# A change to a kernel

A Trainium2 kernel in raw Bass. Each change is traced through the code before it is run; then its result is given, and at the end why.

## The inputs

From the reference program:

~~~python
D_MODEL = 1024
BATCH = 1
SEQ = 256
DEPTH = 2
CTX_LEN = 256
GRID_W = 64
N_MOD = 6
CONV_DIM = 512
CONV_K = 31
MLA_HEADS = 8
Q_LORA = 384
KV_LORA = 256
QK_NOPE = 64
QK_ROPE = 32
V_HEAD = 64
QK_HEAD = QK_NOPE + QK_ROPE
AXIS_PAIRS = QK_ROPE // 4
ROPE_THETA = 10000.0
SOFTMAX_SCALE = 1.0 / math.sqrt(QK_HEAD)
Q_BLOCK = 128
GMLP_DIM = 512
GMLP_GROUPS = 8
GMLP_GROUP_DIM = GMLP_DIM // GMLP_GROUPS
CHUNK = 128
N_BRANCH = 3
COL_Q = 2 * CONV_DIM
COL_KV = COL_Q + Q_LORA
COL_KR = COL_KV + KV_LORA
COL_GM = COL_KR + QK_ROPE
COL_GATE = COL_GM + 2 * GMLP_DIM
IN_DIM = COL_GATE + N_BRANCH * D_MODEL
D_FF = 2816
N_EXPERTS = 8
TOP_K = 2
D_FF_EXPERT = 3584
MOE_BLOCK = 128
N_DENSE_LAYERS = (DEPTH + 1) // 2
N_MOE_LAYERS = DEPTH // 2
RMS_EPS = 1e-6
LN_EPS = 1e-5
kernel_name = "hybrid_conv_mla_gmlp_moe_dit"
~~~

The reference program's inputs, by name, type and shape:

~~~text
x: float32 [1, 256, 1024]
c: float32 [1, 1024]
ctx: float32 [1, 256, 1024]
c_ctx: float32 [1024]
w_mod: float32 [2, 1024, 6144]
b_mod: float32 [2, 6144]
norm_g: float32 [2, 4, 1024]
w_in: float32 [2, 1024, 5792]
b_gate: float32 [2, 3072]
conv_dw: float32 [2, 31, 512]
conv_db: float32 [2, 512]
conv_ln_g: float32 [2, 512]
conv_ln_b: float32 [2, 512]
w_conv_out: float32 [2, 512, 1024]
q_norm_g: float32 [2, 384]
w_uq: float32 [2, 384, 768]
kv_norm_g: float32 [2, 256]
w_ukv: float32 [2, 256, 1024]
w_attn_out: float32 [2, 512, 1024]
gmlp_ln_g: float32 [2, 512]
gmlp_ln_b: float32 [2, 512]
w_spatial: float32 [2, 8, 128, 128]
b_spatial: float32 [2, 8, 128]
w_gmlp_out: float32 [2, 512, 1024]
w_out: float32 [2, 1024, 1024]
ffn_w13: float32 [1, 1024, 5632]
ffn_w2: float32 [1, 2816, 1024]
router_w: float32 [1, 1024, 8]
moe_w13: float32 [1, 8, 1024, 7168]
moe_w2: float32 [1, 8, 3584, 1024]
~~~

## The kernel

This version passes the check below. Parts that the changes do not touch are left out, as marked.

~~~python
from contextlib import ExitStack
import numpy as np
import concourse.bass as bass
from concourse import mybir
F32 = mybir.dt.float32
F32R = mybir.dt.float32r
I32 = mybir.dt.int32
U32 = mybir.dt.uint32
ACT = mybir.ActivationFunctionType
ALU = mybir.AluOpType
AX = mybir.AxisListType
P = 128
D = 1024
KD = D // P
LAT = 256
TOK = 512
LAYERS = 2
# ... lines 18 to 31 left out
CH = 1024
# ... lines 33 to 63 left out
def parts_of(kind):
    return {"a": 2, "g": 2, "w2": 1}.get(kind, 0)
# ... lines 66 to 70 left out
ECH = KD // 2 * HN
EN = 6 * NB
EN_LAST = len(LAST_CHUNKS)
ERAW = 6
ESPLIT = 6
BLOCKS_MIN, BLOCKS_MAX = 4, 11
BLOCKS = BLOCKS_MAX + 1
RC = 468
VECS = 6
# ... lines 80 to 85 stand in the diff
    chunks, accs = [], []
    for L in range(LAYERS):
        for t in (("cg", L, 0), ("ca", L, 0), ("cg", L, 1), ("ca", L, 1), ("kv0", L), ("kv1", L), ("kr", L),
                  ("q0", L), ("q1", L), ("q2", L), ("cg", L, 2), ("ca", L, 2), ("cg", L, 3), ("ca", L, 3)):
            chunks.append(t)
            accs.append(t)
        chunks.append(("uk", L))
        accs += [("uk", L, j) for j in range(4)]
        for j in range(4):
# ... lines 95 to 114 left out
        if L == 0:
            k0 = 0
            for g, n in enumerate(FF_GROUPS):
                for k in range(k0, k0 + n):
                    for s in ("fa", "fg"):
                        chunks.append((s, k))
                        accs.append((s, k))
                for f in range(8):
                    chunks.append(("f2", g, f))
                    accs.append(("f2", g, f))
                k0 += n
    parts = [a for a in accs if (a[0] in ("uk", "uv") and a[2] < 3) or (a[0] == "uq" and a[3] == 0)
             or (a[0] == "br" and a[3] == 0)]
# ... lines 128 to 133 stand in the diff
    return (c - EFIRST) % EN
class Counts:
    def __init__(self):
        self.n = {}
    def next(self, s, k=1):
        self.n[s] = self.n.get(s, 0) + k
        return self.n[s]
def build(nc, A, out):
    with ExitStack() as ctx:
# ... lines 143 to 152 left out
        par = [place(f"par{L}", [P, NPAR], F32) for L in range(LAYERS)]
# ... lines 154 to 197 left out
        mod_s = ([place(f"mod_s{i}", [P, CH], F32, u0 + 4096 * i) for i in range(13)]
                 + [place(f"mod_s{i}", [P, CH], F32, w0 + 16384 + 4096 * (i - 13)) for i in range(13, MOD_START)])
        mod_b = [place(f"mod_b{i}", [P, CH], F32, u0 + 20480 + 4096 * i) for i in range(MOD_B)]
# ... lines 201 to 203 left out
        mod_a = [place(f"mod_a{i}", [P, CH], F32, w) for i, w in enumerate((u0, u0 + 4096, w1 + 37888))]
# ... lines 205 to 277 left out
        before = place("before", [P, 17], F32)
# ... lines 279 to 286 left out
        S = place("S", [P, 2, SLOTS], F32, wsT_at)
# ... lines 288 to 293 left out
        ps = [ctx.enter_context(nc.psum_tensor(f"bank{i}", [P, 512], F32)) for i in range(8)]
        acc_bank = ps[0:2]
        STAT, MISC = ps[2], ps[3]
        sc_bank = ps[4:6]
# ... lines 298 to 308 left out
        chunk_used = sem("chunk_used")
# ... lines 310 to 315 left out
        mods_landed = [sem(f"mods_landed{i}") for i in range(MOD_START)]
        moda_landed = [sem(f"moda_landed{i}") for i in range(MOD_A)]
        modb_landed = [sem(f"modb_landed{i}") for i in range(MOD_B)]
        mod_used = sem("mod_used")
        mod_taken = sem("mod_taken")
        modcol_done = sem("modcol_done")
        mod_rows = sem("mod_rows")
# ... lines 323 to 380 left out
        sct_done = sem("sct_done")
        mt_psum = sem("mt_psum")
        fin_ready = sem("fin_ready")
        out_landed = sem("out_landed")
        def p_(L, name, i=0, n=1):
            c = PCOL[name] + i
            return par[L][:, c:c + n]
        def streams(n):
            return [(0, LAT, 0)] + ([(LAT, TOK, 1)] if n == TOK else [])
# ... lines 390 to 398 stand in the diff
            return len(UNITS[L]) // 4
        def query_pair(L, s):
            j, r = divmod(s + 3, pair_units(L))
            if s == 0:
                return 0
            return j if r == 0 and 1 <= j < 4 else None
        def output_pair(L, s):
            j, r = divmod(s - 3, pair_units(L))
            return j - 1 if r == 0 and 1 <= j <= 4 else None
# ... lines 408 to 417 left out
        def _(sp):
            sp.dma_start(cs32[:], A["cvec"]).then_inc(c_landed, 16)
            sp.dma_start(sel8[:], A["sel8"]).then_inc(c_landed, 16)
            sp.dma_start(hres[:], A["xT"]).then_inc(xt_landed, 16)
            sp.dma_start(ones[:], A["ones"]).then_inc(ones_landed, 16)
            for i in range(MOD_START):
                sp.dma_start(mod_s[i][:], A["mod"][i]).then_inc(mods_landed[i], 16)
                if i == KD:
                    for L in range(LAYERS):
                        sp.dma_start(par[L][:], A["par"][L]).then_inc(par_landed, 16)
# ... lines 428 to 430 left out
            def fetch_first(i):
                fetch(A["moe"][0:1], stored(i + (EFIRST if i < EPRE else -EPRE)), i)
            total = len(CHUNK)
            for c in range(total):
                for i in range(3):
                    if c == CHUNK[("out", 1, 2 * i + 2)]:
                        sp.wait_ge(chunk_used, CHUNK[("gate", 1, 7, 2)] + 1)
# ... lines 438 to 440 left out
                sp.dma_start(raw[c % RAW][:], A["dense"][c]).then_inc(raw_landed[c % RAW], 16)
                if c == RAW - 1:
                    sp.dma_start(ident[:], A["ident"]).then_inc(const_landed, 16)
                    sp.dma_start(rope[:], A["rope"]).then_inc(const_landed, 16)
                for L in range(LAYERS):
                    if c == CHUNK[("gv", L, 2)]:
                        sp.wait_ge(sc_ready, sum(len(UNITS[i]) for i in range(L + 1)))
                        sp.dma_start(wsT[:], A["wsT"][L]).then_inc(layer_landed, 16)
                        sp.dma_start(bsp[:], A["bsp"][L]).then_inc(layer_landed, 16)
            fetch_first(3)
            sp.wait_ge(chunk_used, total)
            sp.dma_start(iota[:], A["iota"]).then_inc(const_landed, 16)
            sp.dma_start(rc[:], A["rc"]).then_inc(const_landed, 16)
            sp.dma_start(rw[:], A["rw"]).then_inc(const_landed, 16)
# ... lines 455 to 461 left out
            with sp.Fori(0, n_last) as it:
                this = sp.value_load(ids_i[0:1, bass.ds(it, 1)], min_val=0, max_val=EXPERTS - 1)
                following = sp.value_load(ids_i[0:1, bass.ds(it + 1, 1)], min_val=0, max_val=EXPERTS - 1)
                for c in range(EN):
# ... lines 466 to 468 left out
                    fetch(A["moe"][bass.ds(following if of_next else this, 1)], stored(m), EPRE + m)
            this = sp.value_load(ids_i[0:1, bass.ds(n_last, 1)], min_val=0, max_val=EXPERTS - 1)
            for m in range(ERAW, EN_LAST):
                sp.wait_ge(e_lo, n_last * EN + (EPRE + m - ERAW + 1))
                fetch(A["moe"][bass.ds(this, 1)], stored(ECHUNKS.index(LAST_CHUNKS[m])), EPRE + m)
            sp.wait_ge(e_lo, n_last * EN + (EPRE + EN_LAST))
            for half in range(2):
                sp.wait_ge(fin_ready, KD // 2 * (half + 1))
                ks = slice(KD // 2 * half, KD // 2 * (half + 1))
                sp.dma_start(out[:, ks, :], hres[:, ks, 0:LAT]).then_inc(out_landed, 16)
# ... lines 479 to 494 stand in the diff
            pool.memset(yl[:].bitcast(F32), 0.0).then_inc(y_lo, 1)
        @block.tensor
        def _(pe):
            n = Counts()
            def mm3(dst, wh, wl, xh, xl, first, last):
                pe.matmul(dst, wh, xh, start=first, stop=False, skip_group_check=True)
                pe.matmul(dst, wh, xl, start=False, stop=False, skip_group_check=True)
                return pe.matmul(dst, wl, xh, start=False, stop=last, skip_group_check=True)
            def weights(key):
# ... lines 504 to 511 left out
            def column_tile(key, xh, xl, nk, ntok, off=0, acc=None, wait_x=None, signal=chunk_used):
# ... lines 513 to 521 left out
            def column_pair(keys, xh, xl, wait_x, ntok):
                ws = [weights(key) for key in keys]
                bs = [bank(key) for key in keys]
                for k in range(KD):
                    pe.wait_ge(x_lo, wait_x[k])
                    cols = slice(k * P, (k + 1) * P)
                    for (wh, wl), b in zip(ws, bs):
                        mm = mm3(b[:, 0:ntok], wh[:, cols], wl[:, cols], xh[:, k, 0:ntok], xl[:, k, 0:ntok],
                                 k == 0, k == KD - 1)
                        if k == KD - 1:
                            mm.then_inc(chunk_used, 1)
            def stat_bank():
                if n.n.get(sumsq_psum):
                    pe.wait_ge(std_ready, n.n[sumsq_psum])
            def add_squares(x, ntok, first, last):
                w = ntok // 4
                for j in range(4):
                    mm = pe.matmul(STAT[32 * j:32 * j + 32, 0:w], ones[:, 0:32], x[:, j * w:(j + 1) * w],
# ... lines 540 to 548 left out
            def sum_squares(nk, src, ntok, quarters=False):
# ... lines 550 to 557 left out
                for k in range(nk):
                    pe.wait_ge(sq_ready, n.next(sq_ready))
                    mm = pe.matmul(STAT[:, 0:ntok], ones[:], src(k), start=(k == 0), stop=(k == nk - 1))
                mm.then_inc(sumsq_psum, 1)
                n.next(sumsq_psum)
            mod_next = [0]
            def mod_chunk():
                i = mod_next[0]
                mod_next[0] += 1
                v, k = i // KD, i % KD
# ... lines 568 to 581 stand in the diff
                                   start=(k == 0), stop=(k == KD - 1), skip_group_check=True)
                mm.then_inc(mod_used, 1)
            def turn_rows(v):
                pe.wait_ge(mod_rows, v + 1)
                for h in range(2):
                    c0 = MOD_COL + 16 * (v % VECS) + 8 * h
                    mm = pe.matmul(column_bank(v)[:, c0:c0 + 8], modrow[v % 2][:, h * P:(h + 1) * P], sel8[:],
                                   start=True, stop=True, skip_group_check=True)
                mm.then_inc(modcol_done, 1)
            pe.wait_ge(c_ready, 2)
            xl_seen = 0
            for L in range(LAYERS):
                nq = live(L)
                if L == 0:
                    for v in range(2):
# ... lines 597 to 600 left out
                        if v == 0:
                            pe.wait_ge(ones_landed, 16)
                            sum_squares(KD, lambda k: t16[:, k, :], TOK, quarters=True)
                            turn_rows(0)
                    turn_rows(1)
                else:
                    for k in range(KD):
                        mod_chunk()
                        if k == KD // 2:
                            spread_roots(TOK)
                    stat_bank()
                    for k in range(KD):
                        pe.wait_ge(sq_ready, n.next(sq_ready))
                        mm = add_squares(t16[:, k, :], TOK, k == 0, k == KD - 1)
                        if k == KD - 1:
                            mm.then_inc(sumsq_psum, 1)
# ... lines 617 to 624 stand in the diff
                column_tile(("cg", L, 1), ah, al, KD, nq)
                column_tile(("ca", L, 1), ah, al, KD, nq)
                for t in ("kv0", "kv1", "kr"):
                    column_tile((t, L), ah, al, KD, TOK)
                for t in ("q0", "q1", "q2"):
                    column_tile((t, L), ah, al, KD, nq)
                column_tile(("cg", L, 2), ah, al, KD, nq)
                sum_squares(2, lambda k: sq5[:, k, :], TOK)
                column_tile(("ca", L, 2), ah, al, KD, nq)
# ... lines 634 to 639 left out
                for j in range(4):
# ... lines 641 to 644 left out
                    mm.then_inc(chunk_used if j == 3 else part, 1)
                units = UNITS[L]
                def queries(j):
                    wh, wl = weights(("uq", L, j))
                    for hh_ in range(2):
# ... lines 650 to 654 left out
                        mm.then_inc(chunk_used if hh_ else part, 1)
                def scores(u):
                    j, h, t = units[u]
# ... lines 658 to 663 left out
                    lo, hi = keys_of(t)
                    pe.matmul(sc_bank[u % 2][:, 0:hi - lo], qT_of(j)[:, h, t * P:(t + 1) * P],
                              kT[:, 2 * j + h, lo:hi], start=True, stop=True).then_inc(sc_ready, 1)
                def turn(u):
                    lo, hi = keys_of(units[u][2])
# ... lines 669 to 671 left out
                    for i in range((hi - lo) // P):
                        mm = pe.transpose(TB[:, i * P:(i + 1) * P], pr[:, u % 2, i * P:(i + 1) * P], ident[:])
                    mm.then_inc(pt_psum, 1)
                def values(u):
                    j, h, t = units[u]
                    lo, hi = keys_of(t)
                    nk = (hi - lo) // P
# ... lines 679 to 683 left out
                    for i in range(nk):
                        mm = pe.matmul(o_bank[u % 2][:, 0:VH], pT[:, u % 2, i * P:(i + 1) * P],
                                       V[:, lo // P + i, (2 * j + h) * VH:(2 * j + h + 1) * VH],
# ... lines 687 to 697 left out
                for t in range(4):
# ... lines 699 to 703 left out
                    mm.then_inc(chunk_used if t == 3 else part, 1)
                stat_bank()
                if L == 0:
                    pe.wait_ge(const_landed, 16 * n_const)
                for s in range(len(units) + 4):
                    if s < len(units):
                        scores(s)
                    if 2 <= s <= len(units) + 1:
                        turn(s - 2)
                    if output_pair(L, s) is not None:
                        outputs(output_pair(L, s))
                    if 3 <= s <= len(units) + 2:
# ... lines 716 to 724 stand in the diff
                for i in range(4):
# ... lines 726 to 733 stand in the diff
                        mm.then_inc(mean_psum, 1)
                    if i == 1:
                        sum_squares(4, lambda k: sq4[:, k, 0:nq], nq)
                stat_bank()
                for k in range(4):
                    pe.wait_ge(conv_sum, 4 * L + k + 1)
                    mm = pe.matmul(STAT[:, 0:nq], ones[:], cacc[:, k, 0:nq], start=(k == 0), stop=(k == 3))
                mm.then_inc(mean_psum, 1)
                for c in range(nq // P):
# ... lines 743 to 751 left out
                for i in range(4):
                    if L or i >= 2:
                        pe.wait_ge(sp_done, 4 * L + i - 1)
                    for c in range(nq // P):
                        for g in range(2):
                            mm = pe.matmul(sc_bank[i % 2][64 * g:64 * g + 64, c * P:(c + 1) * P],
# ... lines 758 to 783 left out
                if L == 0:
                    for k in range(KD):
                        mod_chunk()
                        if k == KD // 2:
                            spread_roots(TOK)
                    stat_bank()
                    for k in range(KD):
                        pe.wait_ge(sq_ready, n.next(sq_ready))
                        mm = add_squares(t16[:, k, :], TOK, k == 0, k == KD - 1)
                        if k == KD - 1:
                            mm.then_inc(sumsq_psum, 1)
# ... lines 795 to 802 stand in the diff
                    spread_roots(nq)
                if L == 0:
                    xw = [xl_seen + k + 1 for k in range(KD)]
                    xl_seen += KD
                    k0 = 0
                    for g, ng in enumerate(FF_GROUPS):
                        for k in range(k0, k0 + ng):
                            if k == 0:
                                column_pair((("fa", 0), ("fg", 0)), ah, al, xw, TOK)
# ... lines 812 to 821 stand in the diff
                            column_tile(("f2", g, f), hh, hl, ng, TOK, wait_x=xw2 if f == 0 else None)
                            if g == 2 and f == 1:
                                stat_bank()
                            if g == 2 and f >= 1:
                                pe.wait_ge(sq_ready, n.next(sq_ready))
                                add_squares(fh[:, (f - 1) % 2, :], TOK, f == 1, False).then_inc(ysq_used, 1)
                        k0 += ng
                    pe.wait_ge(sq_ready, n.next(sq_ready))
                    add_squares(fh[:, 1, :], TOK, False, True).then_inc(sumsq_psum, 1)
                    n.next(sumsq_psum)
            pe.wait_ge(const_landed, 16 * (n_const + 3))
            for k in range(KD):
                pe.wait_ge(ft_in, k + 1)
                mm = pe.matmul(MISC[0:8, 0:LAT], rw[:, k, :], fT[:, k, :], start=(k == 0), stop=(k == KD - 1),
                               skip_group_check=True)
            mm.then_inc(log_psum, 1)
            for t in range(2):
                for half in range(2):
# ... lines 840 to 844 left out
                    if (t, half) == (0, 0):
                        pe.wait_ge(lgt_ready, 1)
                        for u in range(2):
                            mm = pe.matmul(MISC[:, LAT + 8 * u:LAT + 8 * u + 8], lgT[:, u * P:(u + 1) * P],
# ... lines 849 to 852 left out
            pe.matmul(STAT[:, 0:8], U[:], mask[:, 0, :], start=True, stop=True, skip_group_check=True)
            pe.matmul(STAT[:, 8:16], ones[:], mask[:, 0, :], start=True, stop=False, skip_group_check=True)
            pe.matmul(STAT[:, 8:16], U[:], mask[:, 1, :], start=False, stop=True, skip_group_check=True)
            pe.matmul(STAT[:, 16:24], ones[:], mask[:, 0, :], start=True, stop=False, skip_group_check=True)
            pe.matmul(STAT[:, 16:24], ones[:], mask[:, 1, :], start=False, stop=True,
# ... lines 858 to 879 left out
            def turn_slots():
                for t in range(2):
                    mm = pe.transpose(MISC[:, t * P:(t + 1) * P], S[:, t, :], ident[:])
# ... lines 883 to 903 left out
            def iteration(it, steps):
                c = EPRE
                for kind, q, half in steps:
# ... lines 907 to 910 left out
                    elif kind == "gather":
# ... lines 912 to 914 left out
                    elif kind == "turn":
# ... lines 916 to 919 left out
                    elif kind == "w2":
                        if half == 0:
                            pe.wait_ge(hT_lo, it * NB + (q + 1))
                        elif q == 0:
# ... lines 924 to 926 left out
                        for k in range(KQ):
                            cols = slice(k * 512, (k + 1) * 512)
                            mm = mm3((STAT, MISC)[half][:], hTh[:, k, :], hTl[:, k, :], wh[:, cols], wl[:, cols],
# ... lines 930 to 951 left out
        def _(act):
            n = Counts()
            hi_done = [0]
            def round_to(c_last):
                while hi_done[0] <= min(c_last, len(CHUNK) - 1):
                    c = hi_done[0]
                    act.wait_ge(raw_landed[c % RAW], 16 * (c // RAW + 1))
                    if c >= SPLIT:
                        act.wait_ge(chunk_used, c - SPLIT + 1)
# ... lines 961 to 965 left out
            def await_acc(key, chunk=None):
                round_to(CHUNK[chunk or key] + 2)
                act.wait_ge(chunk_used, CHUNK[chunk or key] + 1)
# ... lines 969 to 973 left out
            def root_quarters(ntok):
                w = ntok // 4
                act.wait_ge(sumsq_psum, n.next(sumsq_psum))
                nc.scalar.activation(std[:, 0:w], STAT[:, 0:w], ACT.Sqrt, bias=eps[:, 0:1], scale=1.0 / D
                                     ).then_inc(std_ready, 1)
            def root(ntok, inv_n, which):
                act.wait_ge(sumsq_psum, n.next(sumsq_psum))
                nc.scalar.activation(std[:, 0:ntok], STAT[:, 0:ntok], ACT.Sqrt, bias=eps[:, which:which + 1],
                                     scale=inv_n).then_inc(std_ready, 1)
            def affine_hi(which, ntok, dst, chunks_at=()):
                for k in range(KD):
                    if k in chunks_at:
                        round_to(hi_done[0])
                    for lo, hi, s in streams(ntok):
                        act.wait_ge(norm_t, n.next(norm_t))
                        nc.scalar.activation(dst[:, k, lo:hi], t16[:, k, lo:hi], ACT.Identity,
# ... lines 990 to 995 left out
            def round_e(it, c):
                act.wait_ge(raw_e[c % ERAW], (it * (EN // ERAW) + (c // ERAW + 1)) * 16)
                if not (isinstance(it, int) and c < ESPLIT):
                    act.wait_ge(e_used, it * EN + (c - ESPLIT + 1))
                nc.scalar.copy(ehi[c % ESPLIT][:], eraw[c % ERAW][:]).then_inc(e_hi, 1)
            def copy_rows(v):
                act.wait_ge(mod_used, KD * (v + 1))
                if v >= 2:
                    act.wait_ge(modcol_done, v - 1)
                nc.scalar.copy(modrow[v % 2][:], mod_bank(v)).then_inc(mod_rows, 1)
# ... lines 1006 to 1008 left out
            for L in range(LAYERS):
                nq = live(L)
                if L == 0:
                    act.wait_ge(xt_landed, 16)
                    pre_squares(False)
                    copy_rows(0)
                    root_quarters(TOK)
                    copy_rows(1)
                    act.wait_ge(par_landed, 32)
                    round_to(0)
                    affine_hi(0, TOK, ah, (1, 6))
# ... lines 1020 to 1027 stand in the diff
                    nc.scalar.copy(c32[:, t, 0:ntok], b[:, 0:ntok]).then_inc(free, 1)
                    act.wait_ge(free, ACC[(name, L)] // 2 + 1)
                    nc.scalar.activation(sq5[:, t, 0:ntok], c32[:, t, 0:ntok], ACT.Square).then_inc(sq_ready, 1)
                def conv_gate(i):
                    b, free = await_acc(("cg", L, i))
                    if i >= 2:
                        taken(act, ("ca", L, i - 2))
                    nc.scalar.activation(csig[:, i % 2, 0:nq], b[:, 0:nq], ACT.Sigmoid).then_inc(free, 1)
                    round_to(CHUNK[("ca", L, i)] + 2)
                conv_gate(0)
# ... lines 1038 to 1064 left out
                units = UNITS[L]
# ... lines 1066 to 1070 left out
                        key = ("uq", L, j, hh_)
                        b, free = (await_acc if hh_ else await_part)(key, ("uq", L, j))
                        if nq == TOK:
                            nc.scalar.copy(qT_of(j)[64:96, hh_, LAT:TOK], b[64:96, LAT:TOK])
                        nc.scalar.copy(qT_of(j)[0:64, hh_, 0:nq], b[0:64, 0:nq]).then_inc(sig_ready, 1)
                taken(act, ("ca", L, 3))
                take_queries(0)
                for t in range(4):
                    key = ("uv", L, t)
# ... lines 1080 to 1087 stand in the diff
                        act.wait_ge(pt_psum, base_u + u + 1)
                        if base_u + u >= 2:
                            act.wait_ge(o_psum, base_u + u - 1)
                        nc.scalar.copy(pT[:, u % 2, 0:hi - lo], TB[:, 0:hi - lo]).then_inc(pt_ready, 1)
                    if s < len(units):
                        lo, hi = keys_of(units[s][2])
                        act.wait_ge(negmax_ready, base_u + s + 1)
                        if base_u + s >= 2:
                            act.wait_ge(pt_psum, base_u + s - 1)
                        nc.scalar.activation(pr[:, s % 2, 0:hi - lo], sc_bank[s % 2][:, 0:hi - lo], ACT.Exp,
# ... lines 1098 to 1102 left out
                    if 3 <= s <= len(units) + 2:
                        u = s - 3
                        j, h, t = units[u]
# ... lines 1106 to 1164 left out
                    if f >= 2:
                        act.wait_ge(ysq_used, n.next(ysq_used))
                    nc.scalar.activation(ysq[:, f % 2, 0:nq], y16[:, f, 0:nq], ACT.Square).then_inc(sq_ready, 1)
                n.next(ysq_used, 1)
                root_quarters(nq)
                if L:
                    round_e(0, 0)
                for k in range(KD):
                    act.wait_ge(res_ready, n.next(res_ready))
# ... lines 1174 to 1181 stand in the diff
                        for i in range(ng):
                            k = k0 + i
                            b, free = await_acc(("fa", k))
                            if k >= 2:
                                taken(act, ("fg", k - 2))
                            nc.scalar.activation(fsil[:, k % 2, :], b[:], ACT.Silu).then_inc(free, 1)
# ... lines 1188 to 1195 stand in the diff
                                act.wait_ge(free, ACC[("f2", g, f)] // 2 + 1)
                                if f >= 2:
                                    act.wait_ge(ysq_used, n.next(ysq_used))
                                nc.scalar.activation(fh[:, f % 2, :], y16[:, f, :], ACT.Square).then_inc(sq_ready, 1)
                        k0 += ng
                    n.next(ysq_used, 1)
                    root_quarters(TOK)
            round_e(0, 1)
            for k in range(KD):
# ... lines 1205 to 1208 left out
            nc.scalar.copy(lgT[:], MISC[0:8, 0:LAT]).then_inc(lgt_ready, 1)
# ... lines 1210 to 1219 left out
            def copy_slots(k):
                act.wait_ge(st_psum, k)
                nc.scalar.copy(STr[:], MISC[:, 0:2 * P].rearrange("p (t s) -> p t s", t=2)).then_inc(st_ready, 1)
# ... lines 1223 to 1244 left out
            def iteration(it, steps):
                c = EPRE
                for kind, q, half in steps:
                    if (kind, half) == ("scatter", 1):
                        copy_slots(it + 2)
                    elif kind == "turn":
                        act.wait_ge(hT_psum, it * NB + (q + 1))
                        nc.scalar.copy(hTh[:], ps[4][:].rearrange("p (k s) -> p k s", k=KQ)).then_inc(hT_hi, 1)
                    elif kind == "w2":
                        round_next(it, c + ESPLIT, steps)
                        if q == NB - 1:
                            act.wait_ge(e_used, it * EN + (c + 1))
                            act.wait_ge(sct_psum, it * 4 + 4)
                            nc.scalar.copy(yh[:, half * 512:half * 512 + 512], (STAT, MISC)[half][:]
                                           ).then_inc(y_hi, 1)
                    elif kind in ("a", "g"):
# ... lines 1261 to 1279 left out
        def _(dve):
# ... lines 1281 to 1293 left out
            def await_acc(key, chunk=None):
                rest_to(CHUNK[chunk or key] + 2)
                dve.wait_ge(chunk_used, CHUNK[chunk or key] + 1)
# ... lines 1297 to 1311 left out
            def modulated(which, ntok, dst_h, dst_l, chunks_at=()):
                sts = streams(ntok)
                for k in range(KD + 1):
                    if k in chunks_at:
                        rest_to(lo_done[0])
                    if k < KD:
                        for lo, hi, s in sts:
                            dve.scalar_tensor_tensor(t16[:, k, lo:hi], hres[:, k, lo:hi],
                                                     modc[:, 2 * which, s, k:k + 1], RB[:, lo:hi],
                                                     ALU.mult, ALU.mult).then_inc(norm_t, 1)
                    if k and dst_l is not None:
                        for i, (lo, hi, s) in enumerate(sts):
                            dve.wait_ge(x_hi, n.next(x_hi))
                            ins = dve.scalar_tensor_tensor(
                                dst_l[:, k - 1, lo:hi], t16[:, k - 1, lo:hi],
                                modT[:, s, 24 * which + k - 1:24 * which + k],
                                dst_h[:, k - 1, lo:hi].bitcast(F32), ALU.add, ALU.subtract)
                            if i == len(sts) - 1:
                                ins.then_inc(x_lo, 1)
            def residual(which, ntok, y):
                for k in range(KD):
                    chain(dve.tensor_tensor(y[:, k, 0:ntok], y[:, k, 0:ntok], RB[:, 0:ntok], ALU.mult))
                    sts = streams(ntok)
                    for i, (lo, hi, s) in enumerate(sts):
                        ins = dve.scalar_tensor_tensor(hres[:, k, lo:hi], y[:, k, lo:hi],
                                                       modc[:, 2 * which + 1, s, k:k + 1], hres[:, k, lo:hi],
# ... lines 1338 to 1340 left out
            def taps(count):
                for _ in range(count):
# ... lines 1343 to 1346 left out
                    if t + 1 < TAPS:
                        taps_left.insert(0, [L, i, t + 1])
                    ns = live(L) // LAT
                    src = up[:, i, 0:ns, t:t + LAT]
                    acc = cacc[:, i, 0:ns * LAT].rearrange("p (s t) -> p s t", s=ns)
                    w = p_(L, "conv_dw", TAPS * i + t)
                    if t == 0:
                        ins = dve.tensor_scalar(acc, src, w, p_(L, "conv_db", i), ALU.mult, ALU.add)
                    else:
# ... lines 1356 to 1363 stand in the diff
                                            ALU.add)
                ins.then_inc(mod_taken, 1)
                dve.wait_ge(mod_taken, n.next(mod_taken))
                for s in range(2):
                    for w in range(2):
                        scale, gate = slice(24 * w + 8, 24 * w + 16), slice(24 * w + 16, 24 * w + 24)
                        if lo <= scale.start < hi:
                            chain(dve.scalar_tensor_tensor(modc[:, 2 * w, s, :], modT[:, s, scale], 1.0,
                                                           p_(L, "norm_g", 16 * w, 8), ALU.add, ALU.mult))
                        if lo <= gate.start < hi:
                            chain(dve.tensor_tensor(modc[:, 2 * w + 1, s, :], modT[:, s, gate],
                                                    p_(L, "norm_g", 16 * w + 8, 8), ALU.mult))
            chain(dve.memset(eps[:, 0:1], RMS_EPS))
            chain(dve.memset(eps[:, 1:2], LN_EPS))
            dve.memset(cst[:], 0.0).then_inc(c_ready, 1)
            for L in range(LAYERS):
                nq = live(L)
                invert_quarters(TOK)
                if L == 0:
                    dve.wait_ge(par_landed, 32)
                    modulation(0, 0, 16)
# ... lines 1385 to 1391 stand in the diff
                    b, free = await_acc(("ca", L, i))
                    taken(dve, ("cg", L, i))
                    ns = nq // LAT
                    dve.tensor_tensor(up[:, i, 0:ns, PAD:PAD + LAT],
                                      b[:, 0:nq].rearrange("p (s t) -> p s t", s=ns),
                                      csig[:, i % 2, 0:nq].rearrange("p (s t) -> p s t", s=ns),
                                      ALU.mult).then_inc(free, 1)
                    taken(dve, ("ca", L, i))
                    taps_left.append([L, i, 0])
# ... lines 1401 to 1439 left out
                units = UNITS[L]
# ... lines 1441 to 1454 left out
                for s in range(len(units) + 4):
                    if s < len(units):
                        lo, hi = keys_of(units[s][2])
                        i = s % 2
                        dve.wait_ge(sc_ready, base_u + s + 1)
                        chain(dve.tensor_reduce(rowmax[:, i:i + 1], sc_bank[i][:, 0:hi - lo], AX.X, ALU.max))
                        dve.tensor_scalar(negmax[:, i:i + 1], rowmax[:, i:i + 1], -SCALE, None,
                                          ALU.mult).then_inc(negmax_ready, 1)
                    if 1 <= s <= len(units):
                        u = s - 1
                        dve.wait_ge(exp_ready, base_u + u + 1)
                        if base_u + u >= 4:
                            dve.wait_ge(o_ready, base_u + u - 3)
                        dve.reciprocal(rinv[:, u % 4:u % 4 + 1], rsum[:, u % 2:u % 2 + 1]).then_inc(rinv_ready, 1)
                    taps(TAPS_UNIT[L])
                    out_j = output_pair(L, s)
                    if out_j is not None:
                        dve.wait_ge(x_hi, n.next(x_hi))
                        a = ACC[("ot", L, out_j)]
                        dve.tensor_tensor(ol[:, out_j, 0:nq], acc_bank[a % 2][:, 0:nq],
# ... lines 1475 to 1482 stand in the diff
                def centre(x):
                    chain(dve.tensor_scalar(rstd[:, 0:nq], STAT[:, 0:nq], 1.0 / CONV, None, ALU.mult))
                    for i in range(4):
                        dve.tensor_tensor(x[:, i, 0:nq], x[:, i, 0:nq], rstd[:, 0:nq], ALU.subtract).then_inc(sub_ready, 1)
                    dve.wait_ge(sub_ready, n.next(sub_ready, 4))
                rest_to(CHUNK[("gu", L, 0)] + 2)
                taps(TAPS_GV)
                dve.wait_ge(mean_psum, 2 * L + 1)
                centre(vT)
# ... lines 1492 to 1503 left out
                for i in range(4):
                    dve.wait_ge(sp_psum, 4 * L + i + 1)
                    nch = nq // P
                    chain(dve.tensor_tensor(
                        msum[:, i % 2, 0:nq].rearrange("p (c t) -> p c t", c=nch),
                        sc_bank[i % 2][:, 0:nq].rearrange("p (c t) -> p c t", c=nch),
# ... lines 1510 to 1534 left out
                                              ALU.mult).then_inc(free, 1)
                        dve.wait_ge(free, ACC[key] // 2 + 1)
                    chain(dve.tensor_tensor(m0, m0, gsig[:, 1, 0:nq], ALU.add))
                    dve.tensor_tensor(m0, m0, gsig[:, 2, 0:nq], ALU.add).then_inc(norm_t, 1)
                    lo_of(ml[:, f, 0:nq], m0, mh[:, f, 0:nq])
                for f in range(8):
                    rest_to(CHUNK[("out", L, f)] + 2)
                invert_quarters(nq)
                residual(0, nq, y16)
# ... lines 1544 to 1550 stand in the diff
                            k = k0 + i
                            rest_to(CHUNK[("fa", k)] + 2)
                            b, free = await_acc(("fg", k))
                            taken(dve, ("fa", k))
                            dve.tensor_tensor(fh[:, k % 2, :], b[:], fsil[:, k % 2, :], ALU.mult).then_inc(free, 1)
                            taken(dve, ("fg", k))
                            lo_of(hl[:, i, :], fh[:, k % 2, :], hh[:, i, :])
                        for f in range(8):
                            b, free = await_acc(("f2", g, f))
                            if g == 0:
                                dve.tensor_copy(y16[:, f, :], b[:]).then_inc(free, 1)
# ... lines 1562 to 1567 stand in the diff
                else:
                    modulated(1, LAT, None, None)
            dve.wait_ge(const_landed, 16 * (n_const + 3))
            def rest_e(it, c):
                dve.wait_ge(e_hi, it * EN + (c + 1))
                dve.tensor_tensor(elo[c % ESPLIT][:], eraw[c % ERAW][:], ehi[c % ESPLIT][:].bitcast(F32),
                                  ALU.subtract).then_inc(e_lo, 1)
            def rest_gathered(k):
                for half in range(2):
# ... lines 1577 to 1591 left out
            for t in range(2):
                lg = MISC[:, LAT + 8 * t:LAT + 8 * t + 8]
# ... lines 1594 to 1603 left out
            chain(dve.scalar_tensor_tensor(rr[:], STAT[:, 0:16].rearrange("p (t e) -> p t e", t=2), 1.0, mask[:],
# ... lines 1605 to 1611 left out
            chain(dve.tensor_tensor(valid[:], STAT[:, 16:24].rearrange("p (o e) -> p o e", o=1).broadcast_to([P, 2, 8]),
# ... lines 1613 to 1666 left out
            def iteration(it, steps):
                c = EPRE
                for kind, q, half in steps:
# ... lines 1670 to 1674 left out
                    elif kind == "turn":
# ... lines 1676 to 1678 left out
                    elif kind == "w2":
                        rest_next(it, c + ESPLIT, steps)
                        if q == NB - 1:
                            dve.wait_ge(y_hi, it * 2 + (half + 1))
                            cols = slice(half * 512, half * 512 + 512)
                            dve.tensor_tensor(yl[:, cols], (STAT, MISC)[half][:], yh[:, cols].bitcast(F32),
                                              ALU.subtract).then_inc(y_lo, 1)
                    elif kind in ("a", "g"):
# ... lines 1687 to 1720 left out
def dense_chunk(a, key):
    kind, L = key[0], key[1]
# ... lines 1723 to 1748 left out
    if kind in ("fa", "fg"):
        c = key[1] * P + (FF if kind == "fg" else 0)
# ... lines 1751 to 1771 left out
def kernel(**inputs):
# ... lines 1773 to 1776 left out
    arrays = {
        "xT": tok.T.reshape(KD, P, TOK).transpose(1, 0, 2),
        "cvec": np.stack([a["c"][0], a["c_ctx"]], axis=1).reshape(KD, P, 2).transpose(1, 0, 2),
        "par": np.stack([np.concatenate(
            [a[name][L].reshape(TAPS, 4, P).transpose(2, 1, 0).reshape(P, 4 * TAPS) if name == "conv_dw"
             else a[name][L].reshape(-1, P).T for name, _ in PARAMS], axis=1) for L in range(LAYERS)]),
# ... lines 1783 to 1790 left out
        "mod": a["w_mod"].reshape(LAYERS, KD, P, VECS, 2, 4, P).transpose(0, 3, 1, 2, 5, 4, 6).reshape(-1, P, CH),
        "rope": rotations(),
        "wsT": a["w_spatial"].transpose(0, 3, 1, 2),
        "bsp": np.repeat(a["b_spatial"].reshape(LAYERS, 4, 2, 1, P), 64, axis=3).reshape(
            LAYERS, 4, P, P).transpose(0, 2, 1, 3),
# ... lines 1796 to 1801 left out
    A = {k: nc.dram_tensor(f"in_{k}", v.shape, F32, kind="ExternalInput").ap() for k, v in arrays.items()}
    out = nc.dram_tensor("out_h", (P, KD, LAT), F32, kind="ExternalOutput").ap()
    build(nc, A, out)
    r = run_bass_kernel_spmd(nc, [{f"in_{k}": v for k, v in arrays.items()}], core_ids=[0])
    return r.results[0]["out_h"].transpose(2, 1, 0).reshape(1, LAT, D)
~~~

## The check

Each version is built for the chip and then run in the instruction-level simulator with its race detector on. The run must end, and the outputs must be finite and agree with the reference within bounds. A version can fail by a data race, a semaphore race, a deadlock, NaN or inf, wrong values, a read of memory that it has not written, or a refusal by the build. The simulator fills memory that was never written with NaN and refuses most reads of bytes that still belong to an earlier tile. The race detector takes semaphore waits and drains, with what follows from them, as order. Queue order serves between TensorE's matmuls and transposes, except in the row-tile case below; on another engine it does not order a compute instruction's write after an earlier compute instruction's read, whatever the distance. It also counts as data races, when nothing orders them, two engines on one PSUM bank and 32-partition quadrant, reads included; two matmuls from different row tiles of one tiling mode into one bank and quadrant; and two Pool instructions in which different Q7 cores both read or both write the same 16 partitions, the cores being counted from each operand's start partition. A wait on an engine's compute instruction covers its earlier compute instructions. Most reads of SBUF or PSUM bytes last written under another tensor's name are refused, padding included.

## Change 1, to the kernel above

~~~diff
--- before.py
+++ after.py
@@ -80,6 +80,9 @@
 MOD_START = 2 * KD
 MOD_A = 3
 MOD_B = 8
+MOD_ATT = ((2, 3, 4), (10, 11))
+MOD_ATT_1 = VECS * LAYERS - len(MOD_ATT[1])
+MOD_GAP = MOD_ATT[0][-1] + 1
 MODS = [(L, g, k) for L in range(LAYERS) for g in range(VECS) for k in range(KD)]
 MOD_COL = 256
 def plan():
@@ -128,6 +131,7 @@
     return ({c: i for i, c in enumerate(chunks)}, {a: i for i, a in enumerate(accs)},
             {a: i for i, a in enumerate(parts)})
 CHUNK, ACC, PART = plan()
+FIRST_1 = min((c for c in CHUNK if c[1] == 1 and isinstance(c[0], str) and c[0] not in ("fa", "fg", "f2")), key=CHUNK.get)
 XLO_0 = 8 + 5 + 4 + 4 + 8 + 8 + FF_TILES
 SQ_ALL = 2 * (KD + 5 + 4 + 4 + KD + KD) + KD
 def stored(c):
@@ -390,9 +394,11 @@
         def live(L):
             return TOK if L < LAYERS - 1 else LAT
         def mod_bank(v):
-            return (STAT if 2 <= v < VECS else sc_bank[v % 2])[:, 0:256]
+            return (STAT if v in MOD_ATT[0] + MOD_ATT[1] else sc_bank[v % 2])[:, 0:256]
         def column_bank(v):
-            return STAT if 2 <= v < VECS else MISC
+            return STAT if v in MOD_ATT[0] + MOD_ATT[1] else MISC
+        def att_slot(i):
+            return i - MOD_START if i < MOD_GAP * KD else i - MOD_ATT_1 * KD + len(MOD_ATT[0]) * KD
         UNITS = {L: [(j, h, t) for j in range(4) for h in range(2) for t in range(live(L) // P)]
                  for L in range(LAYERS)}
         def pair_units(L):
@@ -479,16 +485,22 @@
             sp.wait_ge(out_landed, 32)
         @block.gpsimd
         def _(pool):
-            for i in range((VECS - 2) * KD):
-                pool.wait_ge(mod_used, MOD_START + max(i - MOD_A + 1, 0))
-                pool.dma_start(mod_a[i % MOD_A][:], A["mod"][MOD_START + i]).then_inc(moda_landed[i % MOD_A], 16)
+            def fetch_att(i):
+                pool.dma_start(mod_a[att_slot(i) % MOD_A][:], A["mod"][i]).then_inc(moda_landed[att_slot(i) % MOD_A], 16)
+            for i in range(MOD_START, MOD_GAP * KD):
+                pool.wait_ge(mod_used, max(i - MOD_A + 1, MOD_START))
+                fetch_att(i)
             pool.wait_ge(chunk_used, CHUNK[("brg", 0, 7)] + 1)
-            for i in range(VECS * KD):
+            for i in range((MOD_ATT_1 - MOD_GAP) * KD):
                 if i == MOD_B - 1:
                     pool.wait_ge(chunk_used, CHUNK[("out", 0, 0)] + 1)
                 if i >= MOD_B:
-                    pool.wait_ge(mod_used, VECS * KD + i - MOD_B + 1)
-                pool.dma_start(mod_b[i % MOD_B][:], A["mod"][VECS * KD + i]).then_inc(modb_landed[i % MOD_B], 16)
+                    pool.wait_ge(mod_used, MOD_GAP * KD + i - MOD_B + 1)
+                pool.dma_start(mod_b[i % MOD_B][:], A["mod"][MOD_GAP * KD + i]).then_inc(modb_landed[i % MOD_B], 16)
+            pool.wait_ge(chunk_used, CHUNK[FIRST_1] + 1)
+            for i in range(MOD_ATT_1 * KD, LAYERS * VECS * KD):
+                pool.wait_ge(mod_used, max(i - MOD_A + 1, MOD_ATT_1 * KD))
+                fetch_att(i)
             pool.wait_ge(chunk_used, len(CHUNK))
             pool.memset(macc[:], 0.0)
             pool.memset(yh[:].bitcast(F32), 0.0)
@@ -568,14 +580,14 @@
                 if i < MOD_START:
                     pe.wait_ge(mods_landed[i], 16)
                     w = mod_s[i]
-                elif i < VECS * KD:
-                    pe.wait_ge(moda_landed[(i - MOD_START) % MOD_A], 16 * ((i - MOD_START) // MOD_A + 1))
-                    w = mod_a[(i - MOD_START) % MOD_A]
+                elif v in MOD_ATT[0] + MOD_ATT[1]:
+                    pe.wait_ge(moda_landed[att_slot(i) % MOD_A], 16 * (att_slot(i) // MOD_A + 1))
+                    w = mod_a[att_slot(i) % MOD_A]
                 else:
-                    pe.wait_ge(modb_landed[(i - VECS * KD) % MOD_B], 16 * ((i - VECS * KD) // MOD_B + 1))
-                    w = mod_b[(i - VECS * KD) % MOD_B]
+                    pe.wait_ge(modb_landed[(i - MOD_GAP * KD) % MOD_B], 16 * ((i - MOD_GAP * KD) // MOD_B + 1))
+                    w = mod_b[(i - MOD_GAP * KD) % MOD_B]
                 if k == 0 and v >= 2:
-                    pe.wait_ge(mod_rows, v if v < VECS else v - 1)
+                    pe.wait_ge(mod_rows, v if v in MOD_ATT[0] + MOD_ATT[1] else v - 1)
                 b = mod_bank(v)
                 for j in range(4):
                     mm = pe.matmul(b[32 * j:32 * j + 32, :], cst[:, k, :], w[:, 256 * j:256 * j + 256],
@@ -617,8 +629,8 @@
                         mod_chunk()
                     n.next(sumsq_psum)
                     spread_roots(TOK)
-                    turn_rows(2 * VECS - 2)
-                    turn_rows(2 * VECS - 1)
+                    turn_rows(MOD_ATT_1 - 2)
+                    turn_rows(MOD_ATT_1 - 1)
                 xw = [xl_seen + k + 1 for k in range(KD)]
                 xl_seen += KD
                 column_pair((("cg", L, 0), ("ca", L, 0)), ah, al, xw, nq)
@@ -716,9 +728,9 @@
                         values(s - 3)
                     if s and query_pair(L, s) is not None:
                         queries(query_pair(L, s))
-                    if L == 0 and s >= KD and s % KD == 0 and s <= len(units):
-                        turn_rows(1 + s // KD)
-                    if L == 0 and s < (VECS - 2) * KD:
+                    if s and s % KD == 0 and s // KD <= len(MOD_ATT[L]):
+                        turn_rows(MOD_ATT[L][s // KD - 1])
+                    if s < len(MOD_ATT[L]) * KD:
                         mod_chunk()
                 for i in range(4):
                     column_tile(("gv", L, i), ah, al, KD, nq)
@@ -726,8 +738,7 @@
                     column_tile(("gu", L, i), ah, al, KD, nq)
                     if i == 0:
                         stat_bank()
-                        if L == 0:
-                            pe.wait_ge(mod_taken, 2)
+                        pe.wait_ge(mod_taken, (2, 6)[L])
                         taken(pe, ("gv", L, 3))
                         for k in range(4):
                             mm = pe.matmul(STAT[:, 0:nq], ones[:], vT[:, k, 0:nq], start=(k == 0), stop=(k == 3))
@@ -795,8 +806,8 @@
                         mod_chunk()
                     n.next(sumsq_psum)
                     spread_roots(TOK)
-                    turn_rows(VECS)
-                    turn_rows(VECS + 1)
+                    turn_rows(MOD_GAP)
+                    turn_rows(MOD_GAP + 1)
                 else:
                     spread_roots(nq)
                     sum_squares(KD, lambda k: t16[:, k, 0:nq], nq, quarters=True)
@@ -812,10 +823,10 @@
                             else:
                                 column_tile(("fa", k), ah, al, KD, TOK)
                                 column_tile(("fg", k), ah, al, KD, TOK)
-                            if k < 2 * KD:
+                            if k < KD:
                                 mod_chunk()
-                            if k in (KD + 2, 2 * KD + 2):
-                                turn_rows(VECS + 1 + k // KD)
+                            if k == KD + 2:
+                                turn_rows(MOD_GAP + 2)
                         xw2 = [xl_seen + i + 1 for i in range(ng)]
                         xl_seen += ng
                         for f in range(8):
@@ -1020,8 +1031,8 @@
                 else:
                     pre_squares(True)
                     root_quarters(TOK)
-                    copy_rows(2 * VECS - 2)
-                    copy_rows(2 * VECS - 1)
+                    copy_rows(MOD_ATT_1 - 2)
+                    copy_rows(MOD_ATT_1 - 1)
                     affine_hi(0, TOK, ah)
                 def low_rank(t, name, ntok):
                     b, free = await_acc((name, L))
@@ -1080,8 +1091,8 @@
                     b, free = await_part(key, ("uv", L)) if t < 3 else await_acc(key, ("uv", L))
                     nc.scalar.copy(V[:, t, :], b[:]).then_inc(free, 1)
                 for s in range(len(units) + 4):
-                    if L == 0 and s >= KD and s % KD == 0 and s <= len(units):
-                        copy_rows(1 + s // KD)
+                    if s and s % KD == 0 and s // KD <= len(MOD_ATT[L]):
+                        copy_rows(MOD_ATT[L][s // KD - 1])
                     if 2 <= s <= len(units) + 1:
                         u = s - 2
                         lo, hi = keys_of(units[u][2])
@@ -1174,8 +1185,8 @@
                     nc.scalar.activation(t16[:, k, 0:nq], hres[:, k, 0:nq], ACT.Square).then_inc(sq_ready, 1)
                 root_quarters(nq)
                 if L == 0:
-                    copy_rows(VECS)
-                    copy_rows(VECS + 1)
+                    copy_rows(MOD_GAP)
+                    copy_rows(MOD_GAP + 1)
                     affine_hi(1, TOK, ah)
                     k0 = 0
                     for g, ng in enumerate(FF_GROUPS):
@@ -1188,8 +1199,8 @@
                             round_to(CHUNK[("fg", k)] + 2)
                             taken(act, ("fg", k))
                             nc.scalar.copy(hh[:, i, :], fh[:, k % 2, :]).then_inc(x_hi, 1)
-                            if k in (KD, 2 * KD):
-                                copy_rows(VECS + 1 + k // KD)
+                            if k == KD:
+                                copy_rows(MOD_GAP + 2)
                         for f in range(8):
                             b, free = await_acc(("f2", g, f))
                             if g == 2:
@@ -1356,8 +1367,8 @@
                         dve.wait_ge(tap_done[i], (TAPS - 1) * L + t)
                         ins = dve.scalar_tensor_tensor(acc, src, w, acc, ALU.mult, ALU.add)
                     ins.then_inc(tap_done[i] if t < TAPS - 1 else conv_sum, 1)
-            def modulation(L, lo, hi):
-                dve.wait_ge(modcol_done, VECS * L + hi // 8)
+            def modulation(L, lo, hi, turned=None):
+                dve.wait_ge(modcol_done, turned or VECS * L + hi // 8)
                 cols = column_bank(VECS * L + lo // 8)[:, MOD_COL:MOD_COL + 96].rearrange("p (m s) -> p s m", s=2)
                 for s in range(2):
                     ins = dve.tensor_tensor(modT[:, s, lo:hi], cols[:, s, lo:hi], p_(L, "b_mod", lo, hi - lo),
@@ -1385,7 +1396,7 @@
                     dve.wait_ge(xt_landed, 16)
                 modulated(0, TOK, ah, al, (1, 2, 8) if L == 0 else ())
                 if L:
-                    modulation(1, 16, 48)
+                    modulation(1, 16, 32)
                 chain(dve.memset(up[:, :, :, 0:PAD], 0.0))
                 chain(dve.memset(up[:, :, :, PAD + LAT:], 0.0))
                 def conv_input(i):
@@ -1475,8 +1486,7 @@
                                           oh[:, out_j, 0:nq].bitcast(F32), ALU.subtract).then_inc(acc_free[a % 2], 1)
                     if s and query_pair(L, s) is not None:
                         turn_queries(query_pair(L, s))
-                if L == 0:
-                    modulation(0, 16, 48)
+                modulation(L, *((16, 40), (32, 48))[L])
                 for i in range(4):
                     rest_to(CHUNK[("gv", L, i)] + 2)
                     taps(TAPS_GV)
@@ -1544,7 +1554,7 @@
                 invert_quarters(nq)
                 if L == 0:
                     modulated(1, TOK, ah, al)
-                    modulation(1, 0, 16)
+                    modulation(0, 40, 48, MOD_GAP + 2)
                     k0 = 0
                     for g, ng in enumerate(FF_GROUPS):
                         for i in range(ng):
@@ -1562,6 +1572,8 @@
                             else:
                                 dve.tensor_tensor(y16[:, f, :], b[:], y16[:, f, :], ALU.add).then_inc(free, 1)
                         taken(dve, ("f2", g, 7))
+                        if g == 1:
+                            modulation(1, 0, 16)
                         k0 += ng
                     invert_quarters(TOK)
                     residual(1, TOK, y16)
~~~

### Trace

1. Hunks in order.
- Constants: MOD_ATT=((2,3,4),(10,11)), MOD_ATT_1=10, MOD_GAP=5. FIRST_1 is the first layer-1 chunk key.
- `mod_bank`, `column_bank`: STAT for v in 2,3,4,10,11; otherwise sc_bank[v%2] and MISC. `att_slot` numbers the mod_a loads.
- Pool: mod_a loads for chunks 16..39, mod_b for 40..79, and mod_a again for 80..95 after a chunk_used wait.
- PE `mod_chunk`: new landed indices and mod_rows waits.
- PE turns: 8,9 at layer-1 start; 2,3,4 and 10,11 inside attention; 5,6 before the feed-forward; 7 inside it. The mod_taken wait becomes 2 or 6.
- ACT `copy_rows` follows the same numbers.
- DVE `modulation`: gets `turned`; the changed calls are now (0,16,40), (0,40,48), (1,0,16), (1,16,32), (1,32,48).

2. Number of vectors. PE computes 0,1 at the start; 2,3,4 in layer-0 attention (`s < 24`); 5,6 before the feed-forward; 7 for `k < KD`; 8,9 at layer-1 start; 10,11 in layer-1 attention (`s < 16`). The sum is 2+3+2+1+2+2 = 12, or 96 chunks, as MODS has.

3. mod_a slots. For i=16..39 att_slot gives 0..23; for i=80 it gives 80-80+24 = 24; for i=95, 39. Slot 24%3=0 waits for 16*9: loads 0,3,...,24 are nine on slot 0. Reuse: i=19 waits mod_used 17 (chunk 16 used), i=83 waits 81 (chunk 80 used), and i=80,81,82 wait 80. In that last case the older users, chunks 37..39, are long finished. The numbers agree.

4. mod_b slots. Pool i=0..39 loads chunks 40..79. i=8 waits mod_used 49-8 = 40+8-8+1 = 41, so chunk 40 is used. i=39 waits 72, chunk 71 used. PE reads slot (i-40)%8 with 16*((i-40)//8+1); chunk 79 waits 80 on slot 7, its fifth load. Correct.

5. Does pool block PE? After mod_b, pool waits `chunk_used, CHUNK[FIRST_1] + 1`. Keys with c[1]==1 outside fa, fg, f2 start at ("cg",1,0), the first chunk of layer 1. PE increments for it in `column_pair`, which depends on chunks up to 79 only. PE first needs chunk 80 in attention, later. No cycle.

6. Are bytes u0, u0+4096 and w1+37888 free in layer 1 from that point? Feed-forward data of layer 0 ends with `residual(1, TOK, y16)`, which DVE issues before `modulated`; PE's wait on x_lo, then chunk_used, carries that order to pool. Later users in layer 1 follow the same sequence as in layer 0, where mod_a was live through s=31, now through s=15 of 16 units. The wsT load waits sc_ready for all units, and in the earlier version the last mod chunk came after those scores, so that overlap is absent in both layers. Most placements at lines 154 to 286 are left out. Expert prefetch waits for ("gate",1,7,2), after PE has issued every attention matmul, so its waits cover the mod_a reads. No printed line puts a live tensor there.

7. PSUM for the products. v=5 goes to sc_bank[1], v=6 to sc_bank[0], v=7 to [1], v=8 to [0], v=9 to [1]. Waits v-1: v=7 waits mod_rows 6 (vector 5 copied), v=8 waits 7 (6 copied), v=9 waits 8 (7 copied). Swapped parity at v=5: sc_bank[1] was last read by DVE for spatial i=3. The gMLP branch output built from that read feeds the branch matmuls, the merged sum and `out`, all before v=5, so PE has waited on it through its operands (the exact branch waits are left out).

8. STAT in attention of layer 1. `stat_bank()` before the loop has no layer condition, so ACT's last read of STAT is waited on. v=10, k=0 waits mod_rows 10; v=11 waits 11, after `copy_rows(10)`. `turn_rows(10)` at s=8 waits 11 and `turn_rows(11)` at s=16 waits 12. The loop has 20 trips, so s=16 occurs on PE and ACT. In layer 0, s=32 gives 4 <= 3, false, on both.

9. Could ACT and PE lock? At s=16 ACT first waits mod_used 96, given by the chunk at PE's s=15. PE's s=15 needs values(12) and turn(13), whose ACT products come at s=14 or before, or exp at s=13. ACT reaches s=16 and PE's turn_rows(11) then sees 12. modrow reuse: copy_rows(11) waits modcol_done 10, reached with turn 9. Fine.

10. Feed-forward: PE finishes chunk 63 at k=7; ACT `copy_rows(7)` at k=8 waits 64; PE turns at k=10 with mod_rows 8. DVE waits modcol_done 8 after group 1. FF_GROUPS is not printed; three groups of 22 tiles put k=10 before the end of group 1 for any near-even split.

11. DVE ranges. (0,16,40) waits 5 and reads STAT, vectors 2..4; it forms gate 16 and scale 32. (0,40,48,7) waits 7, reads MISC columns 336..351 where v=5 stands, and forms gate 40, before `residual(1)`. (1,0,16) waits 8, vectors 6,7. (1,16,32) waits 10, MISC 8,9, and forms gate 16. (1,32,48) waits 12, STAT 10,11, forming scale 32 and gate 40. All 48 columns of each layer are covered before use.

12. MISC against PE: (0,40,48) waits for both turns 5 and 6, so the bank is quiet. Turn 7 at k=10 follows accumulator waits that DVE meets only after that modulation. (1,0,16) reads after turn 7; PE's next turns, 8 and 9, follow group-2 f2 tiles that DVE frees later. Does v=6 data survive until group 1 ends? Printed feed-forward code writes STAT and accumulators only; a later `start` in MISC clears bits, not data, per the Trainium skill's PSUM page.

13. modT and modc overwrite: (1,0,16) in the feed-forward writes modT 0:16 and modc[0]; layer 0's uses of them ended with its first x_hi waits. modc[3] for `residual(1)` is untouched until (1,32,48).

14. mod_taken: 1 for (0,0,16), 2 for (0,16,40), then 3,4,5,6. PE waits 2 in layer 0 and 6 in layer 1 before the mean matmul into STAT. Both match, so DVE's STAT read is ordered before it.

15. Weighing: every count closes. The riskiest access is the layer-1 mod_a load into u0 and w1+37888, closed by the wait on FIRST_1 with the x_lo chain, placement partly unseen. Second is STAT in layer-1 attention, closed by `pe.wait_ge(mod_taken, (2, 6)[L])`. The forecast is that it passes.

Verdict before the run: it passes the check (chance of passing: 84 in 100).

### Result

The version passed the check.

## Why change 1 passed

A near version failed with a data race:

~~~text
PsumBankConflict: PSUM bank conflict (core 0): DVE READ(bank3) and the earlier PE WRITE(bank3) both use PSUM bank 3, partitions 0-31, and nothing orders them: the earlier instruction is PE instruction #2359 and engine DVE is only synchronized with PE instructions through #2357.
Prior Instruction I-4387 :  PE Matmult out=[dt.float32@bank3_set+264:[[512, 128], [1, 8]]] in=[dt.float32@sel8_55_set:[[8, 128], [1, 8]], dt.float32@modrow0_71_set+128:[[256, 128], [1, 128]]] start_tensor_calc=True stop_tensor_calc=True tile_size=(128, 128) tile_position=(0, 0)  update:S[modcol_done]++1
[cut]
~~~

From that version to this one:

~~~diff
--- before.py
+++ after.py
@@ -1368,6 +1368,6 @@
                         ins = dve.scalar_tensor_tensor(acc, src, w, acc, ALU.mult, ALU.add)
                     ins.then_inc(tap_done[i] if t < TAPS - 1 else conv_sum, 1)
-            def modulation(L, lo, hi):
-                dve.wait_ge(modcol_done, VECS * L + hi // 8)
+            def modulation(L, lo, hi, turned=None):
+                dve.wait_ge(modcol_done, turned or VECS * L + hi // 8)
                 cols = column_bank(VECS * L + lo // 8)[:, MOD_COL:MOD_COL + 96].rearrange("p (m s) -> p s m", s=2)
                 for s in range(2):
@@ -1555,5 +1555,5 @@
                 if L == 0:
                     modulated(1, TOK, ah, al)
-                    modulation(0, 40, 48)
+                    modulation(0, 40, 48, MOD_GAP + 2)
                     k0 = 0
                     for g, ng in enumerate(FF_GROUPS):
~~~

It passes because each read of turned columns waits until its bank is quiet. The most fragile place is `modulation(0, 40, 48, MOD_GAP + 2)`. It reads vector 5 in MISC, bank 3, and PE issues `turn_rows(MOD_GAP + 1)` into the same bank straight after turning vector 5.

The default wait would be `VECS * L + hi // 8` = 6, met once vector 5 is turned. In the near version DVE could then read while PE was still turning vector 6. The message fits exactly: the write goes to `bank3_set+264`, which is 256 + 16·(6 % 6) + 8, the second half of vector 6, from `modrow0`. DVE was synchronized only through #2357, while the write is #2359.

`turned` makes the wait 7, so both turns have finished. Vector 7 is turned at `k == KD + 2`, behind accumulator tiles that DVE frees only after this read.

The deciding rule is the checker's and a skill page's: two engines on one PSUM bank and 32-partition quadrant need an order, even at different columns. The PSUM page calls unordered overlap a hardware error. Neither version has a chip run.

The trace in hindsight. The forecast was right. Step 12 decided it: "(0,40,48) waits for both turns 5 and 6", the wait missing from the near version, although step 15 ranked other accesses higher. One statement in step 6 is false: "so that overlap is absent in both layers". In layer 1 there are 16 units, and at s=15 PE issues `scores(15)`, which completes the count that the `wsT` load awaits, before `mod_chunk()` for chunk 95. Only layer 0 ends its chunks earlier, at s=23 of 32 units. Step 12's "Printed feed-forward code writes STAT and accumulators only" is also false: the printed feed-forward loop calls `mod_chunk()`, which writes vector 7's products to sc_bank[1], and `turn_rows(MOD_GAP + 2)`, which writes MISC at columns 272 to 287. Vector 6 survives because its columns, 256 to 271, are not among them. Steps 6 and 7 rested partly on left-out placements and branch waits, and step 10 guessed the group split. The pass settles those doubts for the simulator's check.

To carry over. When turned vectors are regrouped so that a reader takes one while the next is written to the same PSUM bank, check that the wait covers every write already issued to that bank, not only the columns being read. Check also that the next write there waits for the reader.
